# A change to a kernel

A Trainium2 kernel in raw Bass. Each change is traced through the code before it is run; then its result is given, and at the end why.

## The inputs

From the reference program:

~~~python
D_MODEL = 1024
BATCH = 1
SEQ = 512
DEPTH = 2
GRID_W = 64
CTX_LEN = 256
HEAD_DIM = 64
ATTN_DIM = D_MODEL // 2
N_Q_HEADS = ATTN_DIM // HEAD_DIM
N_KV_HEADS = N_Q_HEADS // 4
Q_PER_KV = N_Q_HEADS // N_KV_HEADS
KV_DIM = N_KV_HEADS * HEAD_DIM
GMLP_DIM = D_MODEL - ATTN_DIM
GMLP_GROUP_DIM = 128
N_GMLP_GROUPS = GMLP_DIM // GMLP_GROUP_DIM
CHUNK = 128
MIX_DIM = ATTN_DIM + GMLP_DIM
IN_DIM = ATTN_DIM + 2 * KV_DIM + 2 * GMLP_DIM
FF_DIM = 4 * D_MODEL
Q_BLOCK = 128
ROPE_THETA = 10000.0
EPS = 1e-6
N_MOD = 6
D_MIX = 1024
MLA_HEADS = 6
MLA_Q_RANK = 256
MLA_KV_RANK = 128
MLA_NOPE = 64
MLA_ROPE = 32
MLA_V = 64
POOL_WINDOWS = (2, 4, 8, 16)
POOL_GROUP = 64
POOL_WIDTH = POOL_GROUP * len(POOL_WINDOWS)
FOX_HEADS = 6
FOX_HEAD_DIM = 64
FOX_GATE_BIAS_INIT = 2.0
BLOCK_Q = 128
D_FF = 2816
IN_Q_A = MLA_Q_RANK
IN_KV_A = MLA_KV_RANK
IN_K_ROPE = MLA_ROPE
IN_POOL = POOL_WIDTH
IN_FOX_QKV = 3 * FOX_HEADS * FOX_HEAD_DIM
IN_FOX_F = FOX_HEADS
_drawn_inputs = setup_inputs
def setup_inputs(seed=0):
    out = dict(first_inputs(seed))
    for name, value in second_inputs(seed + 1).items():
        if name != "x":
            out[name + "_2"] = value
    return out
def setup_inputs(seed=0):
    import zlib
    import numpy as np
    out = dict(_drawn_inputs(seed))
    spreads = {}
    factors = {'ctx': 3.222,
     'norm1_g': 4.04,
     'q_norm_g': 8.0,
     'k_norm_g': 8.0,
     'gmlp_norm_g': 6.942,
     'b_spatial': 7.113,
     'norm2_g': 2.79,
     'ffn1_norm_2': 8.0,
     'mix_norm_2': 7.382,
     'q_a_norm_2': 8.0,
     'kv_a_norm_2': 21.626,
     'pool_scale_2': 8.0,
     'ffn2_norm_2': 8.0,
     'final_norm_2': 7.877}
    for name, (base, spread) in spreads.items():
        noise = np.random.default_rng([zlib.crc32(name.encode()), seed]).standard_normal(out[name].shape)
        drawn = base * np.exp(spread * noise) if base else spread * noise
        out[name] = __import__('jax').numpy.asarray(drawn.astype(out[name].dtype))
    for name, factor in factors.items():
        out[name] = (out[name] * factor).astype(out[name].dtype)
    return out
~~~

## The kernel

This version passes the check below. Parts that the changes do not touch are left out, as marked.

~~~python
import math
import numpy as np
import concourse.bass as bass
from concourse import mybir
F32 = mybir.dt.float32
F32R = mybir.dt.float32r
ALU = mybir.AluOpType
ACT = mybir.ActivationFunctionType
AX = mybir.AxisListType
P = 128
D = 1024
KD = D // P
# ... lines 13 to 79 left out
def build_program(nc, a, out):
    from contextlib import ExitStack
    ctx = ExitStack()
    with ctx:
# ... lines 84 to 164 left out
        names = ("w_hi w_lo chunk_done z_taken gate_taken up_taken silu_ready relu_ready t_ready mid_hi mid_lo r_taken "
                 "sq_done sq_part sq_last rs_col rs_diag rs_cast sumsq sum_ready root_ready rstd_ready norm_t h_hi h_lo "
                 "warm_zero mod_used mod_taken mod_turned mod_added fd_free macc msum madd ws_turned ws_copied g_turned g_var g_root g_rs g_hat g_mixed gm_t gm_hi gm_lo "
                 "k_ms k_root k_rs k_n q_ms q_root q_rs q_rot q_fin k_his k_los q_his q_los v_turned v_copied "
                 "s_ready s_max p_exp p_inv p_norm p_turned pt_act pt_dve pv_done ao_hi ao_lo "
                 "mla_sq mla_ms mla_root mla_n mla_q mla_qc mla_kr mla_qf mla_k mla_kc mla_v mla_vc "
                 "fox_vt fox_vc fox_a fox_e fox_c c_hi c_lo c_rows sel_done o_zero r_const bd_zero pool_s pool_m pool_y pool_t pool_hi pool_lo "
# ... lines 172 to 182 left out
        for n in ("z_taken", "r_taken", "t_ready", "relu_ready", "mid_lo"):
            totals[n] = 2
        totals["gate_taken"] = totals["up_taken"] = totals["silu_ready"] = totals["h_lo"] = 1
        class Stage:
            def __init__(self, kind, counts, chunks=0, **spec):
                self.kind, self.spec = kind, spec
                self.chunk0 = sum(s.chunks for s in stages)
                self.chunks = chunks
                self.base = dict(totals)
                for n, k in counts.items():
                    totals[n] += k
                stages.append(self)
            def __getattr__(self, n):
                return self.spec[n]
            def at(self, name, k):
                return self.base[name] + k
        def add_norm(sets, a_col, b_col, to_h=True, block2=False):
            compact = to_h and any(s.chunks for s in stages)
            n = 1 if compact else len(sets)
            counts = dict(rs_col=1, rs_diag=sum(W[s] // P for s in sets), rs_cast=len(sets)) if compact else dict(rstd_ready=n)
            Stage("norm", dict(counts, sum_ready=1, root_ready=n, norm_t=KD * len(sets), h_hi=KD * len(sets),
                               h_lo=KD * len(sets)), sets=sets, a_col=a_col, b_col=b_col, to_h=to_h, block2=block2, compact=compact)
        def col(r):
            return lambda s, m: pc[:, r + m:r + m + 1]
        def no_shift(s, m):
            return zero_col[:, 0:1]
        Stage("setup", {})
        Stage("mod", {})
        for l in range(L):
            both = ("lat", "ctx")
            more = both if l < L - 1 else ("lat",)
            def a_col(i, l=l):
                return lambda s, m: gains[:, l, i, 0 if s == "lat" else 1, m:m + 1]
            def b_col(i, l=l):
                return lambda s, m: modv[:, l, 24 * i + m, (0 if s == "lat" else 1):(1 if s == "lat" else 2)]
            def gate(i, l=l):
                return lambda s, m: modv[:, l, bass.ds(24 * i + 16 + m, 1), 0 if s == "lat" else 1]
            add_norm(both, a_col(0), b_col(0))
            Stage("linear_z", dict(z_taken=14, ws_turned=1, ws_copied=1, g_turned=2, g_var=2, g_root=2, g_rs=2, g_hat=2, g_mixed=2,
                                   gm_t=4, ws_loaded=80, k_ms=1, k_root=1, k_rs=1, k_n=2, q_ms=2, q_root=2, q_rs=2, q_rot=5, q_fin=5,
                                   k_his=4, k_los=4, q_his=2, q_los=2, v_turned=1, v_copied=1), 14, w="w_in", l=l, sets=both, more=more)
            heads_qk = stages[-1]
            ahead = None
            for s in more[::-1]:
                nq = W[s] // P
                keys = C + T if s == "lat" else C
                U = 8 * nq
                groups = U * (2 if keys > BANK else 1)
                n_prep = 6 if s == "lat" else 8
                Stage("attention", dict(s_ready=U, s_max=U, p_exp=U, p_inv=U, p_norm=U, p_turned=groups, q_his=n_prep, q_los=n_prep,
                                        pt_act=groups // 2, pt_dve=groups // 2, pv_done=U // 2,
                                        ao_hi=4, ao_lo=4, gm_hi=4 * len(more) * (s == "lat"), gm_lo=4 * len(more) * (s == "lat")),
                      first=True, s=s, l=l, nq=nq, heads=8, qk=heads_qk, ahead=ahead, leads=s != "lat", last_keys=s == more[-1],
                      gm=[(s2, g) for s2 in more for g in range(4)] if s == "lat" else [])
                ahead = stages[-1]
            Stage("linear_r", dict(r_taken=8, sumsq=1, sq_part=1, sq_last=len(more)), 8, src="w_out", l=l, sets=more, gate=gate(0), group=None,
                  final=True, kt=KD, prep=None, block2=False)
            add_norm(more, a_col(1), b_col(1))
            for g in range(FF1_GROUPS):
                Stage("linear_sqrelu", dict(relu_ready=8, t_ready=8, mid_hi=8, mid_lo=8), 8, l=l, sets=more, group=g)
                last = g == FF1_GROUPS - 1
                ends = last and l == L - 1
                split_sq = len(more) * (last and not ends)
                Stage("linear_r", dict(r_taken=8, sumsq=1 * last, norm_t=8 * ends, h_hi=8 * ends, h_lo=8 * ends,
                                       sq_part=int(split_sq > 0), sq_last=split_sq), 8,
                      src="w_ff2", l=l, sets=more, gate=gate(1), group=g, final=last, kt=KD,
                      prep=(R_F1, hh_lat, hl_lat) if ends else None, block2=ends)
        lat = ("lat",)
        for l in range(L):
            def half(s, m):
                return 0.5
            def one(s, m):
                return 1.0
            for part in ("ffn1", "mix", "ffn2"):
                if part == "mix":
                    Stage("linear_z2", dict(z_taken=16, sum_ready=1, root_ready=1, rstd_ready=1), 16, l=l, sets=lat)
                    z2 = stages[-1]
                    Stage("mixer2", dict(bd_zero=1, c_hi=1, q_his=4, q_los=4, pool_s=1, pool_m=2, pool_y=2, pool_t=2, pool_hi=2, pool_lo=2, fox_vt=3,
                                         fox_vc=3, fox_a=1, fox_e=2, fox_c=1, mla_sq=3, mla_ms=2, mla_root=2, mla_n=3, mla_q=6,
                                         mla_qc=6, mla_kr=1, mla_qf=6, mla_k=3, mla_kc=12, mla_v=4, mla_vc=4, rf_loaded=48,
# ... lines 263 to 269 stand in the diff
                    Stage("linear_r", dict(r_taken=8, sumsq=1, norm_t=8, h_hi=8, h_lo=8), 8, src="w_out_2", l=l, sets=lat,
                          gate=one, group=None, final=True, kt=KD, prep=(R_F2 + KD * l, h2h, h2l), block2=True, attention=att)
                else:
                    for g in range(F2_GROUPS):
                        n1 = int(g == 0)
                        Stage("linear_glu", dict(gate_taken=FG, up_taken=FG, silu_ready=FG, t_ready=FG, mid_hi=FG, mid_lo=FG,
                                                 sum_ready=n1, root_ready=n1, rstd_ready=n1), 2 * FG, l=l, sets=lat,
                              group=g, part=part, x=(h2h, h2l) if part == "ffn2" else (hh_lat, hl_lat))
                        last = g == F2_GROUPS - 1
                        if part == "ffn1":
                            prep = (R_MX + KD * l, hh_lat, hl_lat)
                        else:
                            prep = (R_F1 + KD * (l + 1), hh_lat, hl_lat) if l < L - 1 else None
                        k = 8 * (last and prep is not None)
                        tail = last and prep is None
                        Stage("linear_r", dict(r_taken=8, sumsq=1 * last, norm_t=k, h_hi=k, h_lo=k, sq_part=1 * tail,
                                               sq_last=1 * tail, y_ready=8 * tail, y_turned=1 * tail), 8,
                              src=part + "_w_down_2", l=l, sets=lat, gate=half, group=g, final=last, kt=FG,
                              prep=prep if last else None, block2=True, tail=tail)
        Stage("finish", dict(sum_ready=1, root_ready=1, rs_col=1, y_turned=1, y_copied=TT, y_scaled=TT))
        linear = [s for s in stages if s.chunks]
        n_chunks = sum(s.chunks for s in stages)
        def kt_of(st):
            return st.spec.get("kt", KD)
        def next_kt(st):
            i = linear.index(st)
            return kt_of(linear[i + 1]) if i + 1 < len(linear) else None
        def chunk_pairs(eng, st, body):
            n = st.chunks // 2
            if n > 1:
                with eng.Fori(0, n - 1) as i:
                    body(i * 2, kt_of(st))
            body(st.chunks - 2, next_kt(st))
        MB = 512
        feed_blocks, feed_pieces, feed_of, feed_ends, feed_right = [], [], {}, {}, {}
        def feed(st, blocks, per_chunk):
            first = len(feed_pieces)
            feed_ends[id(st)] = range(len(feed_blocks), len(feed_blocks) + len(blocks))
            for l, b in blocks:
                for k0 in range(0, KD, 2):
                    feed_pieces.append((len(feed_blocks), k0))
                feed_right[len(feed_blocks)] = st.kind == "linear_sqrelu"
                feed_blocks.append((l, b))
            for c, n in enumerate(per_chunk):
                feed_of[id(st), c] = range(first, first + n)
                first += n
            assert first == len(feed_pieces)
        later = [(1, b) for b in range(12)]
        for st in stages:
            if st.kind == "linear_z" and st.l == 0:
                feed(st, [(0, 4), (0, 5), (0, 6), (0, 7)], [2 if c in (3, 5, 7, 9) else 1 for c in range(12)])
            elif st.kind == "linear_r" and st.src == "w_out" and st.l == 0:
                feed(st, [(0, 8), (0, 9)], [1] * 8)
            elif st.kind == "linear_sqrelu" and st.l == 0 and st.group == 0:
                feed(st, [(0, 10), (0, 11)], [1] * 8)
            elif st.kind in ("linear_sqrelu", "linear_r") and st.l == 0 and later and st.spec.get("src", "w_ff2") == "w_ff2":
                feed(st, [later.pop(0), later.pop(0)], [1] * 8)
        assert not later and len(feed_blocks) == 20
        def feeds(st):
            return id(st) in feed_ends
        def conds_of(l, b):
            return 2 if l == 0 or b < 4 else 1
        def turned_sums(n):
            return n >= 6
        def sum_bank(n, c):
            first, second = ((0, 4), (1, 5)) if feed_right[n] else ((2, 6), (3, 7))
            if conds_of(*feed_blocks[n]) == 1:
                return first[n % 2]
            return (first, second)[n % 2][c]
        def feed_piece(n):
            a0 = 1024 * (n % 3)
            home = scr[:, 2048 + a0:3072 + a0] if feed_pieces[n][0] < 4 else z[:, 5120 + a0:6144 + a0]
            return home.rearrange("p (k m) -> p k m", k=2)
        def feed_acc(n, c):
            if n < 4:
                a0 = 10240 + 1024 * (n % 2) + MB * c
                return scr[:, a0:a0 + MB]
            a0 = 8192 + 1024 * (n % 2) + MB * c
            return z[:, a0:a0 + MB]
        def tile_ds(i):
# ... lines 350 to 376 left out
            return bank(b)[:, 0:8 * nt].rearrange("p (t h) -> p t h", h=8)[:, :, 2 * i0:2 * i1]
        def q_scales(sets, i0, i1):
            nt = TT + CT * ("ctx" in sets)
            return rq[:, 0:nt, 2 * i0:2 * i1]
        def q_scale(st, u):
            hd, qt = unit(st, u)
            t = qt + (TT if st.s == "ctx" else 0)
            return rq[:, t, hd:hd + 1]
        k_all = scr[:, 5120:5888]
        v_all = scr[:, 6656:7424].rearrange("p (t f) -> p t f", t=6)
        wq_b = scr[:, 0:1536].rearrange("p (k h m) -> p k h m", k=2, h=MLA_H)
        wkv_b = scr[:, 11392:12160].rearrange("p (a h f) -> p a h f", a=2, h=MLA_H)
        mla_kt = [scr[:, 1920 + 512 * i:2432 + 512 * i] for i in range(6)]
        mla_qt = [scr[:, 4992 + 512 * i:5504 + 512 * i] for i in range(6)]
        mla_sq = [scr[:, 8064 + 512 * i:8576 + 512 * i] for i in range(3)]
        mla_rs = [scr[:, 9600 + 512 * i:10112 + 512 * i] for i in range(2)]
        mla_tb = z[:, 10240:10752]
        pool_bd = scr[:, 11136:11392].rearrange("p (j m) -> p j m", j=2)
        ctx_hi, ctx_lo = ctx_scr[:, 0:2048], ctx_scr[:, 2048:4096]
        pool_a = ctx_lo[:, 0:1024].rearrange("p (j t) -> p j t", j=2)
        pool_b = ctx_lo[:, 1024:2048].rearrange("p (j t) -> p j t", j=2)
        fox_t = [ctx_hi[0:FOX_H, 512 * i:512 * i + 512] for i in range(4)]
        v_mla = z[:, 16 * T:16 * T + 4 * 384].rearrange("p (t f) -> p t f", t=4)
        x_free = x_ctx[:].rearrange("p k t -> p (k t)")
        def att_p(st, u, n):
            if st.first:
                p0 = (7424, 8192, 3584, 4352)[u % 4]
                return scr[:, p0:p0 + n]
            return (scr[:, 8064:8576], scr[:, 8576:9088], x_free[:, 512:1024], x_free[:, 1024:1536], x_free[:, 1536:2048])[u % 5][:, 0:n]
        def att_pt(st, u, c0, c1):
            p0 = (8960 + 768 * (u % 4)) if st.first else 9088 + 512 * (u % 4)
            return scr[:, p0 + c0:p0 + c1]
        norm_rs = {"lat": scr[:, 0:512], "ctx": scr[:, 512:768]}
        rs_diag = {"lat": scr[:, 0:512], "ctx": scr[:, 512:768]}
        sq_late = {"lat": z[:, 1536:2048], "ctx": z[:, 3584:3840]}
        norm_tmp = [scr[:, 768 + 512 * i:1280 + 512 * i] for i in range(2)]
        sq_tmp = {"lat": z[:, 0:512], "ctx": z[:, 512:768]}
        sq_sum = {"lat": z[:, 768:1280], "ctx": z[:, 1280:1536]}
        rstd2, sq_sum2 = x_free[:, 0:512], x_free[:, 512:1024]
        prep_tmp = [x_free[:, 1024:1536], x_free[:, 1536:2048]]
        glu_t, glu_silu, glu_gate, glu_up, sq_tmp2 = [z[:, 8192 + 512 * i:8704 + 512 * i] for i in range(5)]
        ff_t = {"lat": [z[:, 2048:2560], z[:, 2560:3072]], "ctx": [z[:, 3072:3328], z[:, 3328:3584]]}
        ff_r = {"lat": [z[:, 3584:4096], z[:, 4096:4608]], "ctx": [z[:, 4608:4864], z[:, 4864:5120]]}
        def splits_sum(st):
            return st.final and (not st.block2 or tail(st))
        def tail(st):
            return st.spec.get("tail", False)
        def y_tile(m):
            return z[:, 512 * m:512 * m + 512]
        def y_bank(t, half):
            return ((0, 1, 4, 5), (6, 7, 2, 3))[half][t]
        Y_SUMS = 384
        def late_square(st, s):
            return glu_up if st.block2 else sq_late[s]
        def running_sum(st, s):
            return sq_sum2 if st.block2 else sq_sum[s]
        def rs_cols(sets):
            return rs_col[:, 0:sum(W[s] // P for s in sets)]
        def rs_home(st, s):
            if not st.compact:
                return norm_rs[s]
            return bank({"lat": 2, "ctx": 6}[s], W[s])
        def n_keys(st, qt):
            if st.first:
                return C + T if st.s == "lat" else C
            return (qt + 1) * P
        def key_groups(st, qt):
            n = n_keys(st, qt) // P
            return [range(0, min(4, n))] + ([range(4, n)] if n > 4 else [])
        def unit(st, u):
            pair, r = divmod(u, 2 * st.nq)
            return 2 * pair + r % 2, r // 2
        def pair_ends(st, u):
            return u % (2 * st.nq) == 2 * st.nq - 1
        def pair_bank(st, pair):
            return bank(6 + pair % 2, st.nq * P)
        def all_groups(st):
            found = []
            for u in range(st.heads * st.nq):
                for kts in key_groups(st, unit(st, u)[1]):
# ... lines 457 to 463 stand in the diff
            return st.heads * st.nq
        def steps(st, more):
            return range(units_of(st) + (0 if st.leads else more))
        def older(st, u, back):
            if u >= back:
                return (st, u - back) if u - back < units_of(st) else (None, 0)
            before = st.ahead
            if before and u - back + units_of(before) >= 0:
                return before, u - back + units_of(before)
            return None, 0
        def lag(st):
            return 3 if st.first else 4
        def s_slot(st, u, n):
            if st.first:
                b = 2 * (u % 2)
            else:
                b = 2 + u % 2 if u < S_WIDE else u % 4
            return ps[:, b * BANK:b * BANK + n]
        def s_depth(st, u):
            return 2 if st.first or u < S_WIDE else 4
        def prepares(st, u):
            pair, r = divmod(u, 2 * st.nq)
            at = ((1, 3) if st.nq > 2 else (0, 2)) if st.first or pair > 1 else (3, 5)
            if r not in at:
                return None
            hd = 2 * pair + 2 + at.index(r)
            if st.first:
                if hd < st.heads:
                    return st.s, hd
                return ("lat", hd - st.heads) if st.s == "ctx" else None
            return hd if hd < st.heads else None
        def low_behind(st):
            return 2 if st.nq > 2 else 1
        def q_rows(s, hd):
            r = 64 * (hd % 2)
            q = q_hl[hd % 4]
            return zt(hd // 2, s)[r:r + 64, :], q[r:r + 64, 0:W[s]], q[64 - r:128 - r, 0:W[s]]
        def scr_tile(a0):
            return scr_r[:, a0:a0 + T]
        def split2(hd):
            if hd < MLA_H:
                qh, kh = ((h2h[:, 6, :], h2h[:, 7, :]), (h2l[:, 1, :], h2l[:, 2, :]),
                          (hl_ctx[:, 0:2, :], hl_ctx[:, 2:4, :]), (hl_ctx[:, 4:6, :], hl_ctx[:, 6:8, :]),
                          (hh_ctx[:, 0:2, :], hh_ctx[:, 2:4, :]), (hh_ctx[:, 4:6, :], hh_ctx[:, 6:8, :]))[hd]
                if hd >= 2:
                    qh, kh = (x.rearrange("p k t -> p (k t)") for x in (qh, kh))
                return [qh, scr_tile(4992 + T * hd), kh, scr_tile(1920 + T * hd)]
            f = hd - MLA_H
            if f % 4 == 1:
                return [scr_tile(T * j) for j in range(3)] + [scr_tile(11136)]
            if f % 4 == 3:
                return [scr_tile(1920 + T * j) for j in range(4)]
            t = (hl_ctx if f % 4 == 0 else hh_ctx)[:].rearrange("p k t -> p (k t)")
            return [t[:, T * j:T * j + T] for j in range(4)]
        def split2_of(hd):
            qh, ql, kh, kl = split2(hd)
            if hd < MLA_H:
                own, q, k = slice(0, MLA_D), mla_qt[hd], mla_kt[hd]
            else:
                f = hd - MLA_H
                own, q, k = slice(64 * (f % 2), 64 * (f % 2) + 64), zt(5 + f // 2), zt(8 + f // 2)
            return [(q[own], qh[own], ql[own]), (k[own], kh[own], kl[own])]
        def bias_rows(hd):
            o = 64 - 64 * ((hd - MLA_H) % 2)
            return o, [t[o:o + 64] for t in split2(hd)]
        def k_part(s):
            return k_all[:, C:C + T] if s == "lat" else k_all[:, 0:C]
        Z2_TILES = (2, 0, 1, 14, 3, 4, 11, 12, 13, 5, 8, 6, 9, 7, 10)
        Z2_AHEAD = 10
        PART = 6
        S_WIDE = 32
        def chunk_of(u):
            return Z2_AHEAD + u // PART
        def chunk_ends(u):
            c = chunk_of(u) - 1
            return c if u and u % PART == 0 and c < len(Z2_TILES) else None
        def next_split(u):
            if u < 0:
                return None
            c = 16 if u == S_WIDE - 1 else chunk_ends(u) and chunk_ends(u) + 1
# ... lines 544 to 565 left out
        def mixed_tile(st, k):
            if st.block2 and k < 2:
                return out_home(st.attention, k)
            return hh_lat[:, k, :], hl_lat[:, k, :]
        with nc.Block() as block:
            @block.sync
            def _(sp):
# ... lines 573 to 585 left out
                def load_pieces(st, c):
                    for n in feed_of.get((id(st), c), ()):
# ... lines 588 to 591 left out
                        if n == 16:
                            ctx_att = [s for s in stages if s.kind == "attention"][0]
                            sp.wait_ge(S["q_los"], ctx_att.at("q_los", 8))
# ... lines 595 to 703 left out
            def _(pe):
# ... lines 705 to 828 left out
                def beside_units(st, u):
# ... lines 830 to 870 left out
                    if u == S_WIDE - 2:
# ... lines 872 to 887 left out
                for st in stages:
# ... lines 889 to 1134 left out
                                    wl = w_lo_sb[:, c, k * P:(k + 1) * P]
                                    hi, lo = mixed_tile(st, k)
                                    nc.tensor.matmul(dst, wl, hi, start=(k == order[0]), stop=False)
                                    nc.tensor.matmul(dst, wh, lo, start=False, stop=False)
                                    mm = nc.tensor.matmul(dst, wh, hi, start=False, stop=(k == order[7]))
                                if "ctx" in st.sets:
                                    mm = products(bank(down_banks["ctx"] + c, C), c, KD, hh_ctx, hl_ctx, C)
                                mm.then_inc(S["chunk_done"], 1)
                            if st.block2:
                                run_mixed(st, taken)
                            else:
                                run_linear(st, taken, down_banks, h, splits=[(2, st.chunks, st.sets)])
                        elif tail(st):
                            run_linear(st, taken, down_banks, mid2, inputs="mid_lo", splits=[(0, 2, st.sets)])
                            for c in (2, 4, 6):
                                run_linear(st, taken, down_banks, mid2, splits=[(c, c + 2, st.sets)])
                                if c == 4:
                                    turn_y(st, range(4), range(TT))
                            turn_y(st, (4, 5), (0, 1))
                            pe.wait_ge(S["r_taken"], st.at("r_taken", 7))
                            turn_y(st, (4, 5), (2,))
                            turn_y(st, (6,), (0, 1, 2))
                            pe.wait_ge(S["r_taken"], st.at("r_taken", 8))
                            turn_y(st, (4, 5, 6), (3,))
                            turn_y(st, (7,), (0, 1, 2)).then_inc(S["y_turned"], 1)
                        else:
                            run_linear(st, taken, down_banks, mid1 if st.src == "w_ff2" else mid2, inputs="mid_lo")
                        sums_of(st, (2, 6), "r_taken")
                    elif st.kind == "attention":
                        if st.first:
                            pe.wait_ge(S["z_taken"], st.at("z_taken", 0))
                            pe.wait_ge(S["gm_t"], st.at("gm_t", 0))
                            pe.wait_ge(S["v_copied"], st.at("v_copied", 0))
                        else:
                            pe.wait_ge(S["r_const"], 4)
                            pe.wait_ge(S["mla_vc"], st.mixer.at("mla_vc", 4))
                        U = st.heads * st.nq
                        def scores(u):
                            hd, qt = unit(st, u)
                            n = n_keys(st, qt)
                            if st.at("p_exp", u + 1 - s_depth(st, u)) > 0:
                                pe.wait_ge(S["p_exp"], st.at("p_exp", u + 1 - s_depth(st, u)))
                            if not st.first and u in (S_WIDE, S_WIDE + 1):
                                pe.wait_ge(S["z_taken"], st.z2.at("z_taken", len(Z2_TILES)))
                            dst = s_slot(st, u, n)
                            if st.first and u == 1:
                                pe.wait_ge(S["q_root"], st.at("q_root", -1))
                                if st.l == 0:
                                    pe.wait_ge(S["madd"], 5)
                            if st.first:
                                if qt == 0:
                                    pe.wait_ge(S["q_los"], st.at("q_los", hd - 1))
                                    pe.wait_ge(S["k_los"], st.qk.at("k_los", 2 + 2 * (hd // 4)))
                                q = q_hl[hd % 4][:, qt * P:(qt + 1) * P]
                                for c0 in range(0, n, BANK):
                                    c1 = min(n, c0 + BANK)
                                    nc.tensor.matmul(dst[:, c0:c1], q, k_hi[:, hd // 4, c0:c1], start=True, stop=False)
                                    mm = nc.tensor.matmul(dst[:, c0:c1], q, k_lo[hd // 4][:, c0:c1], start=False, stop=True)
                            else:
                                if qt == 0:
                                    pe.wait_ge(S["q_los"], st.at("q_los", 2 * hd - 2))
                                    if hd >= MLA_H:
                                        f = hd - MLA_H
                                        pe.wait_ge(S["sel_done"], st.at("sel_done", f + 1))
                                        if f < 4:
                                            pe.wait_ge(S["c_rows"], st.at("c_rows", f + 1))
                                            pe.wait_ge(S["c_lo"], st.at("c_lo", f + 1))
                                r1 = MLA_D if hd < MLA_H else P
                                qh, ql, kh, kl = split2(hd)
                                t0, t1 = qt * P, (qt + 1) * P
                                nc.tensor.matmul(dst, ql[0:r1, t0:t1], kh[0:r1, 0:n], start=True, stop=False)
                                nc.tensor.matmul(dst, qh[0:r1, t0:t1], kl[0:r1, 0:n], start=False, stop=False)
                                nc.tensor.matmul(dst, qh[0:r1, t0:t1], kh[0:r1, 0:n], start=False, stop=False)
                                mm = nc.tensor.matmul(dst[:, n - P:n], ident_r[:], mask_r[:], start=False, stop=True)
                            mm.then_inc(S["s_ready"], 1)
                        def turn_p(st, v):
                            groups = all_groups(st)
                            pe.wait_ge(S["p_norm"], st.at("p_norm", v + 1))
                            p = att_p(st, v, n_keys(st, unit(st, v)[1]))
                            for i, (w, kts) in enumerate(groups):
# ... lines 1215 to 1221 stand in the diff
                                    mm = nc.tensor.transpose(bank(4 + i % 2)[:, j * P:(j + 1) * P], p[:, kt * P:(kt + 1) * P],
                                                             ident)
                                mm.then_inc(S["p_turned"], 1)
                        def values(st, v):
                            groups = all_groups(st)
                            hd, qt = unit(st, v)
                            pair = hd // 2
                            done = sum(w <= v for w, _ in groups)
                            for act in (True, False):
                                n = "pt_act" if act else "pt_dve"
                                if copies(st, done, act):
                                    pe.wait_ge(S[n], st.at(n, copies(st, done, act)))
                            if st.first and pair == 0 and qt == 0:
                                pe.wait_ge(S["q_fin"], st.at("q_fin", 0))
                                pe.wait_ge(S["q_root"], st.at("q_root", 0))
                            if not st.first and qt == 0 and pair < 2:
                                pe.wait_ge(S["mla_qc"], st.mixer.at("mla_qc", 3 + pair))
                                pe.wait_ge(S["mla_qf"], st.mixer.at("mla_qf", 3 + pair))
                            if not st.first and v == 2 * st.nq * (MLA_H // 2) + 1:
                                pe.wait_ge(S["fox_vc"], st.mixer.at("fox_vc", 3))
                            if qt == 0 and st.at("ao_lo", pair - 1) > 0:
                                pe.wait_ge(S["ao_lo"], st.at("ao_lo", pair - 1))
                            nk = n_keys(st, qt) // P
                            for kt in range(nk):
                                for r in range(2):
                                    if st.first:
                                        val = v_all[:, kt, 64 * (hd // 4):64 * (hd // 4) + 64]
                                    elif hd < MLA_H:
                                        val = v_mla[:, kt, P * pair + 64 * r:P * pair + 64 * r + 64]
                                    else:
                                        c0 = kt * P + 64 * r
                                        val = zt(11 + (hd - MLA_H) // 2)[:, c0:c0 + 64]
                                    mm = nc.tensor.matmul(pair_bank(st, pair)[64 * r:64 * r + 64, qt * P:(qt + 1) * P], val,
                                                          att_pt(st, v - 1 + r, kt * P, (kt + 1) * P), start=(kt == 0),
                                                          stop=(kt == nk - 1))
                            mm.then_inc(S["pv_done"], 1)
                        for u in steps(st, lag(st) + 2):
                            if u < U:
                                scores(u)
                                if not st.first:
                                    beside_units(st, u)
                            old, v = older(st, u, lag(st))
                            if old:
                                turn_p(old, v)
                            old, v = older(st, u, lag(st) + 2)
                            if old and v % 2:
                                values(old, v)
                    elif st.kind == "finish":
                        pe.wait_ge(S["sumsq"], st.at("sumsq", 0))
                        for t in range(TT):
                            mm = nc.tensor.matmul(bank(y_bank(3, 1))[:, Y_SUMS + t:Y_SUMS + t + 1], sq_sum2[:, t * P:(t + 1) * P],
                                                  konst[:, K_AVG_D:K_AVG_D + 1], start=True, stop=True)
                        mm.then_inc(S["sum_ready"], 1)
                        pe.wait_ge(S["root_ready"], st.at("root_ready", 1))
                        turn_y(stages[-2], (7,), (3,)).then_inc(S["y_turned"], 1)
            @block.scalar
            def _(act):
                def split(g, slot, kt, width=None):
                    if kt is None:
                        return
                    width = width or kt * P
                    if not isinstance(g, int) or g >= 2:
                        act.wait_ge(S["chunk_done"], g - 1)
                    turn = turns(g, slot)
                    act.wait_ge(w_loaded[slot], turn)
                    nc.scalar.activation(w_hi_sb[:, slot, 0:width], w_raw[:, slot, 0:width], ACT.Copy
                                         ).then_inc(S["w_hi"], 1)
                def turns(g, slot):
                    return (g + (2 - slot)) * 8
                def root(dst, src):
                    return nc.scalar.activation(dst, src, ACT.Sqrt, bias=eps_col[:, 0:1])
                def deferred_root(st):
                    use_table(ACT.Sqrt)
                    act.wait_ge(S["sum_ready"], st.at("sum_ready", 1))
                    root(rstd2, bank(4)).then_inc(S["root_ready"], 1)
                table_cols = iter(range(32))
                def use_table(func):
                    c = next(table_cols)
                    nc.scalar.activation(table_out[:, c:c + 1], zero_col[:], func)
                def hi_copy(dst, src, bias=None):
# ... lines 1302 to 1304 left out
                def prepare(qk, s, hd):
# ... lines 1306 to 1310 left out
                    hi_copy(hi, q).then_inc(S["q_his"], 1)
# ... lines 1312 to 1324 left out
                def beside_units(st, u):
# ... lines 1326 to 1341 left out
                    if u == S_WIDE:
# ... lines 1343 to 1348 left out
                def prepare2(st, hd):
                    mx = st.mixer if st.kind == "attention" else st
# ... lines 1351 to 1361 left out
                    for x, hi, lo in split2_of(hd):
                        hi_copy(hi, x).then_inc(S["q_his"], 1)
                    if MLA_H <= hd < MLA_H + 4:
                        o = bias_rows(hd)[0]
                        act.wait_ge(S["o_zero"], st.at("o_zero", hd - MLA_H + 1))
                        hi_copy(split2(hd)[2][o:o + FOX_H], zt(15)[0:FOX_H, :]).then_inc(S["c_rows"], 1)
# ... lines 1368 to 1372 left out
                for st in stages:
# ... lines 1374 to 1599 left out
                    elif st.kind == "attention":
                        if not st.ahead:
                            use_table(ACT.Exp)
                        U = st.heads * st.nq
                        groups = all_groups(st)
                        def copy_parts(st, w):
                            for i, (v, kts) in enumerate(all_groups(st)):
                                if v == w and on_act(st, i):
                                    act.wait_ge(S["p_turned"], st.at("p_turned", i + 1))
                                    if v >= 4 or st.ahead:
                                        act.wait_ge(S["pv_done"], st.at("pv_done", v // 2 - 1))
                                    nc.scalar.activation(pt_dst(st, v, kts), pt_src(i, kts), ACT.Copy
                                                         ).then_inc(S["pt_act"], 1)
                        for u in steps(st, lag(st) + 3):
# ... lines 1614 to 1616 left out
                            if u < U:
                                n = n_keys(st, unit(st, u)[1])
                                act.wait_ge(S["s_max"], st.at("s_max", u + 1))
                                if u > lag(st):
                                    done = sum(v < u - lag(st) for v, _ in groups)
                                    act.wait_ge(S["p_turned"], st.at("p_turned", done))
                                elif st.ahead:
                                    act.wait_ge(S["p_turned"], st.at("p_turned", u - lag(st)))
                                i = u % (lag(st) + 1)
                                nc.scalar.activation(att_p(st, u, n), s_slot(st, u, n), ACT.Exp, bias=nmax[:, i:i + 1],
                                                     scale=q_scale(st, u) if st.first else 1.0,
                                                     accum_out=rsum[:, i:i + 1]).then_inc(S["p_exp"], 1)
                            old, v = older(st, u, lag(st) + 3)
                            if old and pair_ends(old, v) and (old is not st or v < U - 1):
# ... lines 1631 to 1634 left out
                            if u < U and prepares(st, u):
# ... lines 1636 to 1639 left out
                            if not st.first and u < U:
# ... lines 1641 to 1653 left out
            def _(dve):
# ... lines 1655 to 1721 left out
                def prepare(n, s, hd):
                    q, hi, lo = q_rows(s, hd)
                    dve.wait_ge(S["q_his"], n)
                    low(lo, q, hi).then_inc(S["q_los"], 1)
                def prepare2(st, n, hd):
                    for j, (x, hi, lo) in enumerate(split2_of(hd)):
                        dve.wait_ge(S["q_his"], n + j)
                        low(lo, x, hi).then_inc(S["q_los"], 1)
                    if MLA_H <= hd < MLA_H + 4:
                        o = bias_rows(hd)[0]
                        dve.wait_ge(S["o_zero"], st.at("o_zero", hd - MLA_H + 1))
                        low(split2(hd)[2][o + 32:o + 32 + FOX_H], zt(15)[0:FOX_H, :], fox_cr[0:FOX_H, :]
                            ).then_inc(S["c_lo"], 1)
# ... lines 1735 to 1761 left out
                def beside_units(st, u):
# ... lines 1763 to 1778 left out
                    if u == S_WIDE + 2:
# ... lines 1780 to 1791 left out
                for st in stages:
# ... lines 1793 to 1877 left out
                    elif st.kind == "linear_z":
# ... lines 1879 to 1924 left out
                        for c in range(st.chunks):
# ... lines 1926 to 1964 left out
                            if c == 13:
                                turn(2, 3, zt(2))
                                for hd in range(2):
                                    prepare(st.at("q_his", hd + 1), "ctx" if "ctx" in st.more else "lat", hd)
# ... lines 1969 to 1975 left out
                    elif st.kind == "linear_z2":
# ... lines 1977 to 1983 left out
                        for c in range(Z2_AHEAD):
# ... lines 1985 to 2001 left out
                            if c == 8:
                                prepare2(mx, mx.at("q_his", 1), 0)
                                prepare2(mx, mx.at("q_his", 3), 1)
# ... lines 2005 to 2108 left out
                    elif st.kind == "attention":
                        U = st.heads * st.nq
                        n_prep = 0
                        def copy_parts(st, w):
                            for i, (v, kts) in enumerate(all_groups(st)):
                                if v == w and not on_act(st, i):
                                    dve.wait_ge(S["p_turned"], st.at("p_turned", i + 1))
                                    if v >= 4 or st.ahead:
                                        dve.wait_ge(S["pv_done"], st.at("pv_done", v // 2 - 1))
                                    nc.vector.tensor_copy(pt_dst(st, v, kts), pt_src(i, kts)).then_inc(S["pt_dve"], 1)
# ... lines 2119 to 2122 left out
                        for u in steps(st, lag(st) + 3):
                            if not st.first:
                                ahead_of_unit(st, u)
                            if u < U:
                                n = n_keys(st, unit(st, u)[1])
                                i = u % (lag(st) + 1)
                                dve.wait_ge(S["s_ready"], st.at("s_ready", u + 1))
# ... lines 2130 to 2135 left out
                                o.then_inc(S["s_max"], 1)
                            old, v = older(st, u, 1)
                            if old:
                                i = v % (lag(st) + 1)
                                dve.wait_ge(S["p_exp"], st.at("p_exp", u))
                                nc.vector.reciprocal(rinv[:, i:i + 1], rsum[:, i:i + 1]).then_inc(S["p_inv"], 1)
# ... lines 2142 to 2149 left out
                            if 0 <= w < U and prepares(st, w):
                                if st.first:
                                    n_prep += 1
                                    prepare(st.at("q_his", n_prep), *prepares(st, w))
                                else:
                                    n_prep += 2
                                    prepare2(st, st.at("q_his", n_prep - 1), prepares(st, w))
                            if not st.first and u < U:
# ... lines 2158 to 2161 left out
                            if old and pair_ends(old, v) and (old is not st or v < U - 1):
# ... lines 2163 to 2174 left out
            def _(pool):
# ... lines 2176 to 2196 left out
                for st in stages:
# ... lines 2198 to 2208 left out
                    elif st.kind == "attention":
                        for v in range(st.heads * st.nq):
# ... lines 2211 to 2213 left out
                            pool.wait_ge(S["p_inv"], st.at("p_inv", v + 1))
                            nc.gpsimd.tensor_scalar(pr, pr, rinv[:, i:i + 1], 0.0, ALU.mult, ALU.add).then_inc(S["p_norm"], 1)
                            if not st.first and v + 2 < st.heads * st.nq and (prepares(st, v + 2) or 0) >= MLA_H:
                                f = prepares(st, v + 2) - MLA_H
                                o, (qh, ql, kh, kl) = bias_rows(MLA_H + f)
                                pool.wait_ge(S["p_norm"], st.at("p_norm", v + 1))
                                if f < 4:
                                    nc.gpsimd.memset(ql.bitcast(F32), 0.0)
                                    nc.gpsimd.memset(kl.bitcast(F32), 0.0)
                                    nc.gpsimd.memset(kh.bitcast(F32), 0.0).then_inc(S["o_zero"], 1)
                                nc.gpsimd.tensor_copy(qh, sel_b[o:o + 64, f:f + 1].to_broadcast([64, T])
                                                      ).then_inc(S["sel_done"], 1)
                                pool.wait_ge(S["sel_done"], st.at("sel_done", f + 1))
# ... lines 2227 to 2262 left out
~~~

## The check

Each version is built for the chip and then run in the instruction-level simulator with its race detector on. The run must end, and the outputs must be finite and agree with the reference within bounds. A version can fail by a data race, a semaphore race, a deadlock, NaN or inf, wrong values, a read of memory that it has not written, or a refusal by the build. The simulator fills memory that was never written with NaN and refuses most reads of bytes that still belong to an earlier tile.

## Change 1, to the kernel above

~~~diff
--- before.py
+++ after.py
@@ -263,7 +263,7 @@
                                          mla_loaded=128, bd_loaded=64), l=l)
                     mixer = z2.spec["mixer"] = stages[-1]
                     U = 12 * TT
-                    Stage("attention", dict(s_ready=U, s_max=U, p_exp=U, p_inv=U, p_norm=U, p_turned=U, q_his=20, q_los=20, sel_done=6, o_zero=4, c_rows=4, c_lo=4, pt_act=U,
+                    Stage("attention", dict(s_ready=U, s_max=U, p_exp=U, p_inv=U, p_norm=U, p_turned=U, q_his=20, q_los=20, sel_done=6, o_zero=4, c_rows=4, c_lo=4, pt_act=U - 8, pt_dve=8,
                                             pv_done=U // 2, ao_hi=6, ao_lo=6),
                           first=False, s="lat", l=l, nq=TT, heads=12, mixer=mixer, z2=z2, ahead=None, leads=False)
                     att = stages[-1]
@@ -457,7 +457,7 @@
                     found.append((u, kts))
             return found
         def on_act(st, i):
-            return i % 2 == 0 if st.first else True
+            return i % 2 == 0 if st.first or i >= S_WIDE else True
         def copies(st, i, act):
             return sum(on_act(st, j) == act for j in range(i))
         def units_of(st):
@@ -1215,7 +1215,7 @@
                                 if w != v:
                                     continue
                                 if i >= 2 or st.ahead:
-                                    act = on_act(st, i)
+                                    act = on_act(st, i if st.ahead else i - 2)
                                     n = "pt_act" if act else "pt_dve"
                                     pe.wait_ge(S[n], st.at(n, copies(st, i - 1, act)))
                                 for j, kt in enumerate(kts):
~~~

### Trace

1. Hunk by hunk.
- Hunk 1: the block-2 attention stage counts `pt_act=U - 8, pt_dve=8` in place of `pt_act=U`, with U = 12·4 = 48.
- Hunk 2: `on_act` alternates ACT and DVE for block-2 groups i >= S_WIDE = 32. It touches banks 4 and 5, the four `att_pt` slots and the semaphores `pt_act` and `pt_dve`.
- Hunk 3: the PE wait before a transpose bank is reused asks `on_act` about group i-2 unless `st.ahead`.

2. Do the counts match? In block 2 `n_keys` is (qt+1)·128, at most 512, so `key_groups` yields one group per unit and i = v, 0 to 47. Groups 0..31 are on ACT. Of 32..47, the eight even ones are on ACT and the eight odd ones on DVE. That gives 40 and 8, which equals hunk 1. Bases for l=1 therefore start at the right values, and a wait such as `st.at("pt_dve", 1)` there needs the ninth block-2 increment.

3. Parsing and scope. `i % 2 == 0 if st.first or i >= S_WIDE else True` takes the whole `or` as its condition. `S_WIDE` is assigned further down in `build_program`; the printed calls of `on_act` are inside the block or in helpers called from it, after `S_WIDE = 32`. The name resolves.

4. Does PE overwrite a transpose bank still being read? Bank is 4 + i%2, so the previous user is i-2.
- i=2: on_act(0) true, `copies(st, 1, True)` = 1: copy 0.
- i=32: on_act(30) true, `copies(st, 31, True)` = 31: copy 30, bank 4.
- i=33: on_act(31) true, copies over 0..31 = 32: copy 31, bank 5. With plain on_act(33) this would have been `pt_dve` 0, which waits for nothing; hunk 3 removes that.
- i=34: on_act(32) true, copies over 0..32 = 33: copy 32.
- i=35: on_act(33) false, copies over 0..33 on DVE = 1: copy 33.
- i=47: on_act(45) false, odd 33..45 = 7: copy 45.
All name the right copy.

5. First-block stages under hunk 3. With `ahead`, i is used as before. Without it, i-2 has i's parity and i >= 2, so the answer does not change.

6. Does `values` see the DVE data? It loops `for act in (True, False)` and waits `copies(st, done, act)` with done = v+1. At v=33: `pt_act` 33 and `pt_dve` 1. At v=47: 40 and 8. Both the v-1 and v tiles are in place before the matmuls.

7. Does the DVE copy overwrite an `att_pt` slot still read? Slots go by v%4. At v=33 DVE waits `pv_done` v//2-1 = 15, the increment after v=29, the last user of slot 1. At v=35 it waits 16, after v=31, slot 3. PE matmuls complete in program order by the Trainium skill's tensor-engine page. ACT's v=34 waits 16 too, covering v=30. Closed by `dve.wait_ge(S["pv_done"], ...)`.

8. Bank conflicts: ACT reads bank 4 and DVE bank 5 when they overlap. Scores from u=32 use banks 0..3, values use 6 and 7. No shared bank is visible. DVE may read PSUM, and the same `tensor_copy` from `pt_src` to scr already serves first-block groups.

9. Could the in-order DVE queue now lock? The call of DVE's `copy_parts` is in left-out lines, so its step and any `st.first` guard cannot be read. The loop `steps(st, lag(st) + 3)` runs for both kinds, 48+7 steps in block 2. Supposing a call five units behind: copy v at step v+5 needs PE step v+4, whose scores need `p_exp` v+1 and whose turn needs `p_norm` v+1, i.e. `p_inv` from DVE step v+1. All lie earlier. The `pv_done` it needs is from v-4 or earlier. PE's turn of v+2 waits for copy v at PE step v+6, later. No cycle.

10. Is DVE held by `prepare2`? For heads 10 and 11, prepared at units 33 and 35, it waits `q_his` from ACT; pool's `sel_done` work for them follows `p_norm` of units 31 and 33. None of the printed waits reaches a later DVE copy.

11. Later reuse of the transpose banks and slots: PE has waited for both counts in `values(47)`, and the last `pv_done` follows that, so consumers of attention output inherit the DVE order. Semaphore race: `pt_dve` is incremented only by DVE in order.

12. Weighing: the riskiest access is the transpose into bank 5 at i=33 and 35, closed by `on_act(st, i if st.ahead else i - 2)` with `copies(st, i - 1, act)`. The residual risk is the unseen DVE call site; a missing call would hang. The printed lines forecast a pass.

Verdict before the run: it passes the check (chance of passing: 86 in 100).

### Result

The version passed the check. It also gave the right result on a Trainium2 chip.

## Why change 1 passed

A near version deadlocked:

~~~text
DeadlockException: Deadlock detected!
simulate(): machine quiescent with 44 timeline(s) still parked — deadlock:
  core 0 I-10655: parked on SemWait { wait: SyncWait { sync_type: semaphore, id: 166, ant_name: Some("pt_act"), wait_mode: sem_ge_imm, wait_value: Some(121), wait_reg: None }, receive_overhead_ns: 29 }
  core 0 I-1248: parked on SemWait { wait: SyncWait { sync_type: semaphore, id: 101, ant_name: Some("w_lo"), wait_mode: sem_ge_imm, wait_value: Some(389), wait_reg: None }, receive_overhead_ns: 0 }
[cut]
~~~

From that version to this one:

~~~diff
--- before.py
+++ after.py
@@ -264,5 +264,5 @@
                     mixer = z2.spec["mixer"] = stages[-1]
                     U = 12 * TT
-                    Stage("attention", dict(s_ready=U, s_max=U, p_exp=U, p_inv=U, p_norm=U, p_turned=U, q_his=20, q_los=20, sel_done=6, o_zero=4, c_rows=4, c_lo=4, pt_act=U,
+                    Stage("attention", dict(s_ready=U, s_max=U, p_exp=U, p_inv=U, p_norm=U, p_turned=U, q_his=20, q_los=20, sel_done=6, o_zero=4, c_rows=4, c_lo=4, pt_act=U - 8, pt_dve=8,
                                             pv_done=U // 2, ao_hi=6, ao_lo=6),
                           first=False, s="lat", l=l, nq=TT, heads=12, mixer=mixer, z2=z2, ahead=None, leads=False)
~~~

The easiest place to break is the bookkeeping between stages. `at` returns `self.base[name] + k`, and the bases come from the declared counts, so they must equal the increments actually made. In block 2 `on_act` gives ACT groups 0 to 31 and the even ones of 32 to 47, which is 40. DVE gets 8. The line `pt_act=U - 8, pt_dve=8` says exactly that.

The near version still declared `pt_act=U`. Block 1 leaves `pt_act` at 8 + 32 + 32 = 72. The declared 48 then puts the second block-2 attention stage at base 120, while only 72 + 40 = 112 increments exist. PE's wait before the transpose of group 2 is `copies(st, 1, True)` = 1, hence 121, the parked value; no earlier wait in the printed code asks for it. ACT can add only groups 0 and 1, reaching 114. The other parked timelines likely follow from this one. With the right count the base is 112 and the wait is 113.

Within a stage, `on_act(st, i if st.ahead else i - 2)` names the engine that last read the bank. Group 33 thus waits for ACT's copy of 31, and group 35 for DVE's copy of 33. The deciding rule is in the code: declared counts equal real increments.

The trace in hindsight. Step 2 decided it: it counted 40 and 8, matched them to hunk 1 and tied them to the bases for l=1, which is what the near version got wrong. Steps 4, 6 and 7 closed the bank, value and slot waits; their numbers recount correctly. Step 9 rested on a guess, "Supposing a call five units behind", because DVE's call of `copy_parts` is left out. The passing run settles that the call exists for block 2 and that the queues do not lock. Step 12 ranked the bank 5 transpose as riskiest; the near run shows the stage count was an equally sharp place.

To carry over. When copies move from one engine's semaphore to another's in a kernel whose stage bases are summed from declared counts, recount both semaphores per stage and work out the first wait of the next stage that uses them. Check too that the bank-reuse wait names the engine of the previous user, not of the new one.
